# A change to a kernel

A Trainium2 kernel in raw Bass. Each change is traced through the code before it is run; then its result is given, and at the end why.

## The inputs

From the reference program:

~~~python
D_MODEL = 1024
BATCH = 1
SEQ = 1024
DEPTH = 2
N_EVEN = (DEPTH + 1) // 2
N_ODD = DEPTH // 2
MLA_HEADS = 8
MLA_NOPE = 64
MLA_ROPE = 32
MLA_V = 64
MLA_Q_RANK = 256
MLA_KV_RANK = 128
MLA_WIDTH = MLA_HEADS * MLA_V
ROPE_BASE = 10000.0
Q_BLOCK = 128
S5_WIDTH = 256
S5_GROUP = 16
S5_GROUPS = S5_WIDTH // S5_GROUP
S5_STATE = 64
DT_MIN = 1e-3
DT_MAX = 1e-1
GLA_HEADS = 4
GLA_KEY_WIDTH = D_MODEL // 2
GLA_WIDTH = D_MODEL
GLA_DK = GLA_KEY_WIDTH // GLA_HEADS
GLA_DV = GLA_WIDTH // GLA_HEADS
GLA_GATE_RANK = 16
GLA_GATE_NORM = 16.0
GLA_CHUNK = 64
EVEN_SPLITS = (MLA_Q_RANK, MLA_KV_RANK, MLA_ROPE, MLA_WIDTH, S5_WIDTH, S5_WIDTH)
EVEN_IN = sum(EVEN_SPLITS)
EVEN_MIX = MLA_WIDTH + S5_WIDTH
ODD_SPLITS = (GLA_KEY_WIDTH, GLA_KEY_WIDTH, GLA_WIDTH, GLA_GATE_RANK, GLA_WIDTH)
ODD_IN = sum(ODD_SPLITS)
ODD_MIX = GLA_WIDTH
DEEPNORM_ALPHA = (2 * DEPTH) ** 0.25
DEEPNORM_BETA = (8 * DEPTH) ** -0.25
LN_EPS = 1e-5
RMS_EPS = 1e-6
~~~

The reference program's inputs, by name, type and shape:

~~~text
x: float32 [1, 1024, 1024]
positions: int32 [1, 1024]
ln_g: float32 [2, 1024]
ln_b: float32 [2, 1024]
even_w_in: float32 [1, 1024, 1440]
mla_q_norm: float32 [1, 256]
mla_kv_norm: float32 [1, 128]
mla_w_uq: float32 [1, 256, 768]
mla_w_ukv: float32 [1, 128, 1024]
s5_a_re: float32 [1, 16, 64]
s5_a_im: float32 [1, 16, 64]
s5_log_dt: float32 [1, 16]
s5_b_re: float32 [1, 16, 64, 16]
s5_b_im: float32 [1, 16, 64, 16]
s5_c_re: float32 [1, 16, 16, 64]
s5_c_im: float32 [1, 16, 16, 64]
s5_d: float32 [1, 256]
s5_w_glu: float32 [1, 256, 256]
s5_b_glu: float32 [1, 256]
even_w_out: float32 [1, 768, 1024]
odd_w_in: float32 [1, 1024, 3088]
gla_w_gk2: float32 [1, 16, 512]
gla_b_gk: float32 [1, 512]
gla_g_norm: float32 [1, 256]
odd_w_out: float32 [1, 1024, 1024]
~~~

## The kernel

This version passes the check below. Parts that the changes do not touch are left out, as marked.

~~~python
import math
from collections import defaultdict
from contextlib import ExitStack
import concourse.bass as bass
from concourse import mybir
import numpy as np
F32 = mybir.dt.float32
BF16 = mybir.dt.bfloat16
F32R = mybir.dt.float32r
I32 = mybir.dt.int32
ALU = mybir.AluOpType
ACT = mybir.ActivationFunctionType
AX_X = mybir.AxisListType.X
P = 128
# ... lines 15 to 18 left out
    first = 6.28125
# ... lines 20 to 30 left out
        before = {self.last_on[b] for b in banks if b in self.last_on}
# ... lines 32 to 34 left out
    def bank(self, job):
        return self.jobs[job][0][0]
    def full(self, job):
        return self.sems[self.jobs[job][0]][0]
    def free(self, job):
        return self.sems[self.jobs[job][0]][1]
    def claim(self, pe, job):
        for old in self.jobs[job][2]:
            pe.wait_ge(self.free(old), self.jobs[old][1])
    def filled(self, engine, job):
        engine.wait_ge(self.full(job), self.jobs[job][1])
    def drained(self, engine, job):
        engine.wait_ge(self.free(job), self.jobs[job][1])
class Steps:
    def __init__(self, engine, own, plan):
        self.engine, self.own, self.plan = engine, own, plan
        self.counts, self.last = defaultdict(int), None
    def __call__(self, ins, signal=None):
# ... lines 53 to 57 left out
    def frees(self, ins, job):
        ins.then_inc(self.plan.free(job), 1)
        self.last = (self.plan.free(job), self.plan.jobs[job][1])
        self.settle()
    def settle(self):
        self.engine.wait_ge(*self.last)
def hybrid_trunk(nc, x, x_cols, ln_g, ln_b, even_w_in, pos_cols, vec_cols, s5_rows, s5_skip, mla_w_uq,
                 mla_w_ukv, s5_w_glu, even_w_out, odd_w_in, gla_w_gk2, odd_w_out, out):
    S, D = x.shape[1:]
    NT, KD = S // P, D // P
    RQ, RKV = mla_w_uq.shape[1], mla_w_ukv.shape[1]
    H, NOPE, ROPE, VD = 8, 64, 32, 64
    HALF, QK = ROPE // 2, NOPE + ROPE
    GS, G = s5_skip.shape
    NS = P // 2
    W5 = G * GS
    LC = P // GS
    NC5 = S // LC
    MIX = H * VD + W5
    NA = RQ + RKV + ROPE
    GH, GDK, GDV, GC = 4, 128, 256, 64
    GKW, GW, GR = GH * GDK, GH * GDV, gla_w_gk2.shape[0] // 6
# ... lines 80 to 83 left out
    w_in0, w_in1 = even_w_in[0], odd_w_in[0]
    c_g0 = NA
    c_u = c_g0 + H * VD
    c_gs = c_u + W5
    c_gk = 2 * GKW + GW
    c_end0 = c_gs + W5
    with ExitStack() as ctx:
        def sem(name):
            return ctx.enter_context(nc.semaphore(name))
        base = (nc.sbuf_base + 31) // 32 * 32
        def at(name, offset, shape, dt=F32):
            return nc.alloc_sbuf_tensor_at(name, shape, dt, offset=base + offset * 4)
        cursor = [0]
        def own(name, shape, dt=F32):
# ... lines 98 to 107 left out
        norm_w, gla_c = vecs[:, 0:3], vecs[:, 3:11]
# ... lines 109 to 118 left out
        gk2 = own("gk2", [6 * GR, GKW])
        o = cursor[0]
# ... lines 121 to 126 stand in the diff
        RC = RB + KD * c_end0
        RD = RC + 8192
        def split_pair(name, offset, shape):
            size = int(np.prod(shape[1:]))
            return (at(name + "_raw", offset, shape), at(name + "_hi", offset + size, shape, F32R),
                    at(name + "_lo", offset, shape, F32R))
# ... lines 133 to 152 left out
        wg0 = [split_pair(f"wg0_{s}", RB + (4096 + 1024 * s) % 7168, [P, 512]) for s in range(7)]
        wa = [split_pair(f"wa{s}", D3 + 2 * NA * s, [P, NA]) for s in range(3)]
        wu = [split_pair(f"wu{s}", D6 + 512 * s, [P, W5]) for s in range(4)]
        wgs = [split_pair(f"wgs{s}", D3 + 512 * s, [P, W5]) for s in range(4)]
# ... lines 157 to 166 left out
        NTAB = LC + 1 + NC5
# ... lines 168 to 171 left out
        for name, shape, dt in (
            ("rows", [P, 3 * G + 4 * G * GS], F32), ("dts", [P, 3, G], F32), ("dti", [P, G], I32),
            ("par", [P, 2, G], F32),
            ("exi", [P, G * (LC + 1)], I32), ("Dt", [GS, G], F32), ("DD", [GS, G, GS], F32),
            ("u_rows", [P, 2, LC, NC5], F32),
        ):
# ... lines 178 to 196 left out
        YT = at("YT", RB + 7424, [P, 2, S])
# ... lines 198 to 213 left out
        x1T_hi = at("x1T_hi", RA, [P, KD, S], F32R)
        x1T_lo = at("x1T_lo", RC, [P, KD, S], F32R)
# ... lines 216 to 218 left out
        low_parts = at("low_parts", RB + 10240, [6 * GR, S], F32R)
        gk2_parts = at("gk2_parts", RD + 18944, [6 * GR, GKW], F32R)
        V1 = at("V1", RD, [P, NT, GW])
        SG = at("SG", RD + 8192, [P, NT, GW])
# ... lines 223 to 229 stand in the diff
        w_gk_raw = at("w_gk_raw", E2 + 4096, [P, KD, GR])
        w_gk = at("w_gk", E2 + 4096 + KD * GR, [P, KD, 2 * GR], F32R)
        ends = at("ends", E2 + 4096 + 3 * KD * GR, [P, GH, NCH])
        resets = at("resets", RD + 12288, [P, 512])
        two_ends = at("two_ends", E2 + 4096 + 3 * KD * GR + 64, [P, GH, NT])
        assert (E2 + 4096 + 3 * KD * GR + 96) * 4 <= nc.sbuf_usable_end - base
        w_out1 = (at("w_out1_raw", RC, [P, KD, D]), at("w_out1_hi", RA, [P, KD, D], F32R),
# ... lines 237 to 242 left out
        att = at("att", E2 + 1024, [P, 2, GH, P])
# ... lines 244 to 264 left out
        s5_m_set, s5_b_set, s5_nx_set, s5_n2_set = map(sem, ("s5_m_set", "s5_b_set", "s5_nx_set", "s5_n2_set"))
# ... lines 266 to 279 left out
        x1_stored = [sem(f"x1_stored{s}") for s in range(2)]
        x1_hi_set = sem("x1_hi_set")
# ... lines 282 to 304 stand in the diff
        u_chunks = u_dram.ap() if not isinstance(u_dram, bass.AP) else u_dram
        x1_rows = x1_dram.ap() if not isinstance(x1_dram, bass.AP) else x1_dram
        plan = PsumPlan(sem)
        turn, order = [0], list(range(8))
        def ring(*job):
            plan.give(job, order[turn[0] % 8])
            turn[0] += 1
# ... lines 312 to 344 left out
        for what, n in middle_steps():
# ... lines 346 to 392 left out
        for what, n in attention_steps():
# ... lines 394 to 426 left out
        for h in range(GH + 1):
            for m in range(2 * h, 2 * h + 2 if h < GH else 0):
                plan.give(("gate", m), 6 + m % 2)
            for m in range(max(1, 2 * h - 1), min(2 * h + 1, 2 * GH)):
# ... lines 431 to 440 stand in the diff
            yield "kT1", 0
            yield "at", 0
# ... lines 443 to 464 left out
        for what, n in gla_steps():
            if what in ("kT1", "at"):
                ring(what, n)
            else:
                ring({"o": "o1"}.get(what, what), n, 0)
                ring({"o": "o1"}.get(what, what), n, 1)
# ... lines 471 to 478 stand in the diff
            return psum[:, plan.bank(job), :]
        def squares(act, step, i):
            plan.drained(act, ("ina", i))
# ... lines 482 to 491 left out
        def copy_probs(engine, step, number, first, blocks):
# ... lines 493 to 495 left out
            dst, src = probT[:, number % 4, 0:blocks * P], bank("pt", number)[:, 0:blocks * P]
            ins = engine.activation(dst, src, ACT.Copy) if engine is nc.scalar else engine.tensor_copy(dst, src)
# ... lines 498 to 505 left out
        def y_turned(engine, step, m, n):
            plan.filled(engine, ("yT", m, n))
            dst = YT[:, m, :].rearrange("p (c t) -> p t c", t=LC)[:, 4 * n:4 * n + 4, :]
# ... lines 509 to 539 left out
        def matrix_part(engine, step, work_, q, dst, n, a, left, b, right, op, signal):
            g = slice(4 * q, 4 * q + 4)
            shape = [P, 4, n, GS]
# ... lines 543 to 550 left out
        def _(sp):
# ... lines 552 to 559 left out
            def slice_load(name, n):
                ring_ = slices[name]
                slot, (c, k) = n % len(ring_), divmod(n, KD)
# ... lines 563 to 570 stand in the diff
                    slice_load("gate0", k)
                for half in range(2 if k == 0 else 1):
                    s = slice(half * 512, (half + 1) * 512 if k == 0 else S)
# ... lines 574 to 583 left out
            await_slice(sp, "ina", KD - 1)
# ... lines 585 to 588 left out
            for m in range(2):
                for n in range(2):
                    plan.drained(sp, ("inu", m, n))
# ... lines 592 to 599 left out
            await_slice(sp, "gs", KD - 1)
# ... lines 601 to 607 left out
            for q in range(4):
                plan.drained(sp, ("K", q))
# ... lines 610 to 612 left out
            for i in range(NT):
                plan.drained(sp, ("cT", i))
# ... lines 615 to 622 left out
            sp.dma_start(w_gk_raw[:, :, :], weight_rows(w_in1, c_gk, c_gk + GR)).then_inc(wgk_loaded, 16)
            def wqk_load(h):
                for n in range(2):
                    sp.dma_start(wqk[h % 2][0][:, :, n, :],
                                 weight_rows(w_in1, n * GKW + h * P, n * GKW + (h + 1) * P)).then_inc(wqk_loaded[h % 2], 16)
            for q in range(4):
                plan.drained(sp, ("v", q))
# ... lines 630 to 638 left out
            for i in range(NT):
                if i >= 2:
                    plan.drained(sp, ("z0", i - 2, 1))
                sp.dma_start(x_res[:, i % 2, :], x[0, i * P:(i + 1) * P, :]).then_inc(xres_loaded[i % 2], 16)
                if i == 1:
                    sp.wait_ge(gated, NT)
                    for n, w in enumerate((ln_g, ln_b)):
                        sp.dma_start(ln_gb[:, n, :], w[0:1, :].partition_broadcast(P)).then_inc(ln0_loaded, 16)
                if i >= 2:
                    sp.wait_ge(x1_set, 2 * (i - 1))
                    sp.dma_start(x1_rows[(i - 2) * P:(i - 1) * P, :], zn[:, i % 2, :]).then_inc(x1_stored[i % 2], 16)
# ... lines 650 to 683 stand in the diff
                if i >= LAG:
                    j = i - LAG
# ... lines 686 to 697 stand in the diff
            step(pool.memset(ident[:, :], 0.0))
            step(pool.affine_select(out=ident[:, :], in_=ident[:, :], compare_op=ALU.not_equal, fill=1.0,
                                    base=0, pattern=[[-1, P]], channel_multiplier=1), ident_set)
# ... lines 701 to 713 left out
            step(pool.affine_select(out=ident_b[:, :], in_=ident_b[:, :], compare_op=ALU.not_equal, fill=1.0,
                                    base=0, pattern=[[-1, P]], channel_multiplier=1))
# ... lines 716 to 734 left out
            def split(raw, hi, lo, signal):
                step(pool.tensor_copy(hi, raw))
                step(pool.tensor_tensor(lo, raw, hi.bitcast(F32), ALU.subtract), signal)
# ... lines 738 to 742 left out
            for i in range(NT):
                plan.drained(pool, ("q", i, 0))
                plan.drained(pool, ("q", i, 1))
# ... lines 746 to 750 left out
                    w_out0_split_slice(i - 1, 0, 48)
            def wqk_split_head(h):
# ... lines 753 to 762 stand in the diff
            pool.wait_ge(wgk_loaded, 16)
            split(w_gk_raw[:, :, :], w_gk[:, :, 0:GR], w_gk[:, :, GR:2 * GR], wgk_split)
            wqk_split_head(0)
            pool.wait_ge(ln0_loaded, 32)
            for i in range(NT):
# ... lines 768 to 772 left out
                if i == 1:
                    pool.wait_ge(small_loaded, 16 * 3)
                    step(pool.tensor_copy(gk2_parts[:, :], gk2[:, :]))
# ... lines 776 to 788 stand in the diff
                if i >= 2:
                    plan.filled(pool, ("at", i - 2))
                first, second = slice(2 * i * GC, (2 * i + 1) * GC), slice((2 * i + 1) * GC, (2 * i + 2) * GC)
# ... lines 792 to 796 left out
            pool.wait_ge(ln1_loaded, 32)
            for i in range(NT + LAG):
# ... lines 799 to 805 stand in the diff
                    for c, decays in enumerate((ends[:, :, 2 * i - 1:2 * i], two_ends[:, :, i:i + 1])):
                        step(pool.tensor_tensor(QS[:, i % 2, :, c * GC:(c + 1) * GC],
# ... lines 808 to 817 left out
        def _(act):
            step = Steps(act, act_step, plan)
            def slice_hi(name, n):
                ring_ = slices[name]
                act.wait_ge(slice_loaded[name][n % len(ring_)], 16 * (n // len(ring_) + 1))
                raw, hi, _ = ring_[n % len(ring_)]
# ... lines 824 to 922 left out
            def mix_hi_tile(i):
                cols = slice(i * P, (i + 1) * P)
                plan.drained(act, ("OT", i))
# ... lines 926 to 960 left out
            for h in range(GH + 1):
# ... lines 962 to 971 left out
                if h:
                    act.wait_ge(scanned, 2 * h)
                    if h >= 2:
                        act.wait_ge(qk_set, 2 * h - 2)
                    step(act.activation(dec[:, :, 0, :], cum[:, :, :], ACT.Exp, scale=1.0 / 16))
                    step(act.activation(dec[:, :, 1, :], cum[:, :, :], ACT.Exp, scale=-1.0 / 16), decay_set)
                if h < GH:
# ... lines 979 to 1001 stand in the diff
                    if i >= 2:
                        plan.filled(act, ("ks", i - 2, 1))
                    step.frees(act.activation(kTok[:, i % 2, :, :], bank("kT1", i).rearrange("p (h d) -> p h d", h=GH),
                                              ACT.Copy), ("kT1", i))
                elif what == "o":
# ... lines 1007 to 1011 left out
                            step.settle()
                    r = 36 + 4 * (i % 2)
# ... lines 1014 to 1021 stand in the diff
                        if half == 0:
                            y1t_free(act, i)
# ... lines 1024 to 1030 left out
        def _(vec):
# ... lines 1032 to 1175 left out
                step.frees(vec.tensor_copy(cqkv[:, i, :], bank("ina", i)[:, 0:NA]), ("ina", i))
# ... lines 1177 to 1275 left out
            for what, n in attention_steps():
# ... lines 1277 to 1287 left out
                elif what == "av" and heads[n][1] == H - 1:
                    i = heads[n][0]
                    plan.filled(vec, ("o", i))
                    plan.drained(vec, ("s", n))
# ... lines 1292 to 1315 left out
                    step.frees(vec.tensor_tensor(x1T_lo[at_], bank("x1T", j, half).rearrange("p (k t) -> p k t", k=4),
                                                 x1T_hi[at_].bitcast(F32), ALU.subtract), ("x1T", j, half))
# ... lines 1318 to 1321 left out
            for h in range(GH + 1):
# ... lines 1323 to 1330 left out
                    step.frees(vec.tensor_tensor(KI[:, h - 1, s], bank("k1", m), dec[:, n, 1, :], ALU.mult),
                               ("k1", m))
                    step(vec.tensor_copy(ends[:, h - 1, 8 * n:8 * n + 8],
                                         dec[:, n, 0, :].rearrange("p (c t) -> p c t", t=GC)[:, :, GC - 1]), qk_set)
                for n in range(2 if h < GH else 0):
                    vec.wait_ge(soft_set, h + 1)
                    z = zb[:, n, :]
                    serial(vec.scalar_tensor_tensor(z, z, 0.0, soft[:, n, :], ALU.min, ALU.subtract))
# ... lines 1339 to 1351 stand in the diff
                    if i >= 2:
                        plan.filled(vec, ("o1", i - 2, 1))
                    step.frees(vec.copy_predicated(att[:, i % 2, :, :], tile_tri[:, :, :],
                                                   bank("at", i).rearrange("p (h c) -> p h c", h=GH)), ("at", i))
                elif what == "ks":
                    for hp in range(2):
                        plan.filled(vec, ("ks", i, hp))
                        for j in range(2):
                            h = 2 * hp + j
                            src = bank("ks", i, hp)[:, j * GDV:(j + 1) * GDV]
                            if i == 0:
                                ins = vec.tensor_copy(state[:, 0, h, :], src)
                            else:
                                ins = vec.scalar_tensor_tensor(state[:, i % 2, h, :], state[:, (i - 1) % 2, h, :],
# ... lines 1366 to 1371 left out
                elif what == "o":
                    vec.wait_ge(ms_set, i + 1)
                    serial(vec.reciprocal(stat[:, 44:48], stat[:, 36 + 4 * (i % 2):40 + 4 * (i % 2)]))
                    for hp in range(2):
                        for j in range(2):
                            h = 2 * hp + j
                            s = slice(h * GDV, (h + 1) * GDV)
                            ins = vec.scalar_tensor_tensor(SG[:, i, s], bank("o1", i, hp)[:, j * GDV:(j + 1) * GDV],
                                                           stat[:, 44 + h:45 + h], SG[:, i, s], ALU.mult, ALU.mult)
                            if j:
                                step.frees(ins, ("o1", i, hp))
# ... lines 1383 to 1390 stand in the diff
                        ks = slice(4 * half, 4 * half + 4)
                        hi, lo = Y1T[y1t_slot(i)]
                        step.frees(vec.tensor_tensor(lo[:, ks, :],
                                                     bank("yT1", i, half).rearrange("p (k t) -> p k t", k=4),
                                                     hi[:, ks, :].bitcast(F32), ALU.subtract), ("yT1", i, half))
                elif what == "z1":
                    vec.wait_ge(x1_back[i % 4], 16 * (i // 4 + 1))
                    layer_norm(SG[:, i, :], V1[:, i, :], "z1", i, NT + i)
                    if i == NT - 1:
                        vec.wait_ge(ln1_loaded, 32)
# ... lines 1401 to 1404 left out
        def _(pe):
            def group(job, out, pairs, last=True):
                for k, (lhsT, rhs) in enumerate(pairs):
                    mm = pe.matmul(out, lhsT, rhs, start=(k == 0), stop=(k == len(pairs) - 1))
                if last:
                    mm.then_inc(plan.full(job), 1)
            def turned(job, blocks, identity=ident):
                plan.claim(pe, job)
                for k, (block_in, rows) in enumerate(blocks):
                    cols = block_in.shape[0]
                    mm = pe.transpose(bank(*job)[0:rows, k * P:k * P + cols], block_in, identity[0:cols, 0:cols])
                mm.then_inc(plan.full(job), 1)
            def split_pairs(pairs):
                return [pair for (a_hi, a_lo), (b_hi, b_lo) in pairs
                        for pair in ((a_hi, b_hi), (a_hi, b_lo), (a_lo, b_hi))]
            pe.wait_ge(ident_set, 1)
            def by_slices(name, chunks, products):
                ring_ = slices[name]
                for c in range(chunks):
                    for k in range(KD):
                        n = c * KD + k
                        pe.wait_ge(slice_split[name], n + 1)
                        claimed = set()
                        for job, c0, c1, last, pairs in products(c, k, [w_[:, :] for w_ in ring_[n % len(ring_)][1:]]):
                            if k == 0 and job not in claimed:
                                plan.claim(pe, job)
                                claimed.add(job)
                            pairs = split_pairs([pairs])
                            for j, (lhsT, rhs) in enumerate(pairs):
                                mm = pe.matmul(bank(*job)[:, c0:c1], lhsT, rhs, start=(k == 0 and j == 0 and c0 == 0),
                                               stop=(k == KD - 1 and j == len(pairs) - 1), skip_group_check=True)
                            if k == KD - 1 and last:
                                mm.then_inc(plan.full(job), 1)
                        if k < KD - 1:
                            mm.then_inc(slice_used[name], 1)
# ... lines 1440 to 1453 left out
            by_slices("gate0", 1, gate_tiles)
            by_slices("ina", 1, token_tiles("ina", NA))
# ... lines 1456 to 1577 left out
            for what, n in attention_steps():
# ... lines 1579 to 1587 left out
                elif what == "pt":
                    plan.drained(pe, ("s", n))
# ... lines 1590 to 1593 left out
                elif what == "av":
# ... lines 1595 to 1598 left out
                    for number, first, blocks in pt_jobs[i, h]:
                        plan.drained(pe, ("pt", number))
# ... lines 1601 to 1605 left out
                    mm.then_inc(plan.full(("o", i)) if h == H - 1 else pv_done, 1)
# ... lines 1607 to 1621 left out
            def gate_z(m):
                h, n = m // 2, m % 2
                plan.drained(pe, ("gk", n))
# ... lines 1625 to 1634 left out
            for i in range(NT // 2):
                for half in range(2):
                    plan.drained(pe, ("x1T", i, half))
# ... lines 1638 to 1642 left out
            for i in range(NT // 2, NT):
                for half in range(2):
                    plan.drained(pe, ("x1T", i, half))
            low_rank(1)
            pe.wait_ge(gk2_split, 1)
            for h in range(GH + 1):
                for m in range(2 * h, 2 * h + 2 if h < GH else 0):
# ... lines 1650 to 1662 stand in the diff
                    turned(("kT1", i), [(KS[i % 2][:, h, :], P) for h in range(GH)])
                elif what == "at":
                    plan.claim(pe, ("at", i))
                    for h in range(GH):
                        for c, keys in enumerate((KI[:, h, i * P:(i + 1) * P], KS[i % 2][:, h, :])):
                            c0 = c * GC
                            group(("at", i), bank("at", i)[:, h * P + c0:h * P + c0 + GC],
                                  [(keys, QD[:, h, i * P + c0:i * P + c0 + GC])], last=(h == GH - 1 and c == 1))
                elif what == "ks":
                    plan.drained(pe, ("kT1", i))
# ... lines 1673 to 1678 left out
                elif what == "o":
                    plan.drained(pe, ("at", i))
                    if i:
                        plan.drained(pe, ("ks", i - 1, 0))
                        plan.drained(pe, ("ks", i - 1, 1))
# ... lines 1684 to 1691 left out
                elif what == "yT1":
                    plan.drained(pe, ("o1", i, 0))
                    plan.drained(pe, ("o1", i, 1))
                    for half in range(2):
# ... lines 1696 to 1702 stand in the diff
                        plan.claim(pe, ("z1", i, n))
                        group(("z1", i, n), bank("z1", i, n),
                              split_pairs([([y[:, k, :] for y in Y1T[y1t_slot(i)]],
# ... lines 1706 to 1744 left out
~~~

## The check

Each version is built for the chip and then run in the instruction-level simulator with its race detector on. The run must end, and the outputs must be finite and agree with the reference within bounds. A version can fail by a data race, a semaphore race, a deadlock, NaN or inf, wrong values, a read of memory that it has not written, or a refusal by the build. The simulator fills memory that was never written with NaN and refuses most reads of bytes that still belong to an earlier tile.

## Change 1, to the kernel above

~~~diff
--- before.py
+++ after.py
@@ -121,6 +121,7 @@
         rot = at("rot", o, [P, 3, 512])
         w_glu = at("w_glu", o + 1536, [P, 2, W5])
         ln_gb = at("ln_gb", o, [P, 2, D])
+        ln_at = o
         cursor[0] += 2048
         RA = cursor[0]
         RB = RA + KD * S
@@ -223,7 +224,16 @@
         E2 = RD + 16384
         wqk = [split_pair(f"wqk{s}", RD + (4096, 13824)[s], [P, KD, 2, P]) for s in range(2)]
         wv = [split_pair(f"wv{s}", RD + 8192 + 1024 * s, [P, 512]) for s in range(4)]
-        wg = [split_pair(f"wg{s}", RB + 8192 + 1024 * s, [P, 512]) for s in range(3)]
+        x1_hi_raw, x1_lo_raw = at("x1_hi_raw", RA, [P, KD, S]), at("x1_lo_raw", RC, [P, KD, S])
+        sum_raw = at("sum_raw", RD + 4096, [P, 4, 512])
+        s2_raw, s2_lo = at("s2_raw", RD + 6144, [P, 4, 512]), at("s2_lo", RD + 6144, [P, 4, 512], F32R)
+        s2_hi = at("s2_hi", RD + 12288, [P, 4, 512], F32R)
+        vg_at = [(E2 + 2048, E2 + 2560, E2 + 1024, E2 + 1536, E2, E2 + 512),
+                 (E2 + 3072, E2 + 3584, RB + 8192, RB + 8704, RB + 9216, RB + 9728),
+                 (RB + 10240, RB + 10752, ln_at, ln_at + 512, ln_at + 1024, ln_at + 1536)]
+        vg_raw = [[at(f"vg{s}_raw{j}", a, [P, 512]) for j, a in enumerate(slot[:4])] for s, slot in enumerate(vg_at)]
+        vg_hi = [at(f"vg{s}_hi", slot[4], [P, 512], F32R) for s, slot in enumerate(vg_at)]
+        vg_lo = [at(f"vg{s}_lo", slot[5], [P, 512], F32R) for s, slot in enumerate(vg_at)]
         zb = at("zb", RD + 17920, [P, 2, 512])
         soft = at("soft", RD + 12800, [P, 2, 512])
         cum = at("cum", RD + 19456, [P, 2, 512])
@@ -282,23 +292,29 @@
         wgk_loaded = sem("wgk_loaded")
         wqk_loaded = [sem(f"wqk_loaded{s}") for s in range(2)]
         wgk_split, wqk_split = sem("wgk_split"), sem("wqk_split")
-        slices = {"gate0": wg0, "ina": wa, "u": wu, "gs": wgs, "v1": wv, "g1": wg}
-        slice_cols = {"gate0": c_g0, "ina": 0, "u": c_u, "gs": c_gs, "v1": 2 * GKW, "g1": c_gk + GR}
+        slices = {"gate0": wg0, "ina": wa, "u": wu, "gs": wgs}
+        slice_cols = {"gate0": c_g0, "ina": 0, "u": c_u, "gs": c_gs}
         slice_hi_set = {name: sem(f"{name}_slice_hi_set") for name in ("gate0", "ina", "u", "gs")}
         slice_loaded = {name: [sem(f"{name}_slice_loaded{s}") for s in range(len(ring_))]
                         for name, ring_ in slices.items()}
         slice_split = {name: sem(f"{name}_slice_split") for name in slices}
         slice_used = {name: sem(f"{name}_slice_used") for name in slices}
+        v_first_loaded, v_first_split = sem("v_first_loaded"), sem("v_first_split")
+        vg_loaded = [sem(f"vg_loaded{s}") for s in range(3)]
+        vg_pool_sum, vg_vec_sum, vg_hi_set, vg_split, vg_used = map(
+            sem, ("vg_pool_sum", "vg_vec_sum", "vg_hi_set", "vg_split", "vg_used"))
+        s1_s3_set, s2_s4_set, rows_hi_set, rows_split = map(
+            sem, ("s1_s3_set", "s2_s4_set", "rows_hi_set", "rows_split"))
         soft_set, scanned, decay_set = sem("soft_set"), sem("scanned"), sem("decay_set")
         qk_set = sem("qk_set")
-        w_out1_loaded, ln1_loaded = [sem(f"w_out1_loaded{q}") for q in range(4)], sem("ln1_loaded")
+        w_out1_loaded, ln1_loaded = [sem(f"w_out1_loaded{q}") for q in range(3)], sem("ln1_loaded")
         w_out1_hi_set, w_out1_split = sem("w_out1_hi_set"), sem("w_out1_split")
         two_ends_set = sem("two_ends_set")
         ks_set, qs_set, ms_set = sem("ks_set"), sem("qs_set"), sem("ms_set")
         yT1_hi_set = sem("yT1_hi_set")
         x1_back = [sem(f"x1_back{s}") for s in range(4)]
         y_set, y_last_set = sem("y_set"), sem("y_last_set")
-        y_stored = [sem(f"y_stored{s}") for s in range(2)]
+        y_stored = sem("y_stored")
         psum = ctx.enter_context(nc.psum_tensor("psum", [P, 8, 512], F32))
         x1_dram = nc.dram_tensor("x1_scratch", [S, D], F32, kind="Internal")
         u_dram = nc.dram_tensor("u_scratch", [W5, LC, NC5], F32, kind="Internal")
@@ -431,10 +447,42 @@
                 plan.give(("q1", m), (2 * m + 1) % 6)
                 plan.give(("k1", m), (2 * m + 2) % 6)
         turn[0], order[:] = 0, [5, 0, 6, 7, 1, 2, 3, 4]
-        for what in ("v1", "g1"):
-            for c in range(2):
-                for i in range(NT):
-                    ring(what, c, i)
+        A11, A12, S2, S3, A22, S1, S4 = range(7)
+        PIECES = {A11: ((0, 0),), A12: ((1, 0),), S2: ((1, 1), (0, 1), (0, 0)), S3: ((1, 1), (0, 1)),
+                  A22: ((1, 0), (1, 1), (0, 1), (0, 0)), S1: ((0, 1), (0, 0)), S4: ((1, 1),)}
+        ADDS_TO = (A12, A22, S4)
+        NVG = 56
+        for product in range(7):
+            for name in ("v1", "g1"):
+                for t in range(4):
+                    ring(name, product, t)
+        def vg_slice(n):
+            step_, k = divmod(n, 4)
+            return step_ // 2, ("v1", "g1")[step_ % 2], k
+        def vg_pieces(n):
+            return PIECES[vg_slice(n)[0]]
+        def vg_landed(n):
+            return 16 * sum(len(vg_pieces(m)) for m in range(4, n + 1) if m % 3 == n % 3)
+        def vg_pool_sums(n):
+            return sum(len(vg_pieces(m)) >= 2 for m in range(n + 1))
+        def vg_vec_sums(n):
+            return sum(len(vg_pieces(m)) >= 3 for m in range(n + 1))
+        def vg_done(engine, n):
+            product, name, k = vg_slice(n)
+            if k == 3:
+                plan.filled(engine, (name, product, 3))
+            else:
+                engine.wait_ge(vg_used, n // 4 * 3 + k + 1)
+        first_rows, last_rows = slice(0, 512), slice(512, S)
+        row_parts = {A11: (slice(0, 4), first_rows), A12: (slice(4, 8), first_rows), S3: (slice(0, 4), last_rows),
+                     A22: (slice(4, 8), last_rows), S1: (slice(4, 8), first_rows), S4: (slice(0, 4), first_rows)}
+        def row_sum(product, k):
+            if product == S2:
+                return s2_raw[:, k, :], s2_hi[:, k, :], s2_lo[:, k, :]
+            ks, cols = row_parts[product]
+            raw = sum_raw[:, k, :] if product == S1 else x1_lo_raw[:, ks.start + k, cols]
+            return raw, x1T_hi[:, ks.start + k, cols], x1T_lo[:, ks.start + k, cols]
+        ROW_SUMS = (S2, S3, S1, S4)
         LAST = 5 * P
         LAG = 3
         def gla_steps():
@@ -471,8 +519,8 @@
         def await_slice(engine, name, n):
             c, k = divmod(n, KD)
             if k == KD - 1:
-                plan.filled(engine, {"u": ("inu", 1, 1), "gs": ("ings", 1, 1), "gate0": ("gate0", NT - 1), "ina": ("ina", NT - 1)}.get(
-                    name, (name, c, NT - 1)))
+                plan.filled(engine, {"u": ("inu", 1, 1), "gs": ("ings", 1, 1), "gate0": ("gate0", NT - 1),
+                                     "ina": ("ina", NT - 1)}[name])
             else:
                 engine.wait_ge(slice_used[name], c * (KD - 1) + k + 1)
         def bank(*job):
@@ -563,8 +611,8 @@
                 if n >= len(ring_):
                     await_slice(sp, name, n - len(ring_))
                 raw = ring_[slot][0]
-                c0, w = slice_cols[name] + c * 512, w_in1 if name in ("v1", "g1") else w_in0
-                sp.dma_start(raw[:, :], w[k * P:(k + 1) * P, c0:c0 + raw.shape[1]]).then_inc(
+                c0 = slice_cols[name] + c * 512
+                sp.dma_start(raw[:, :], w_in0[k * P:(k + 1) * P, c0:c0 + raw.shape[1]]).then_inc(
                     slice_loaded[name][slot], 16)
             for k in range(KD):
                 if k < 7:
@@ -650,34 +698,42 @@
             for i in range(NT - 2, NT):
                 sp.wait_ge(x1_set, 2 * (i + 1))
                 sp.dma_start(x1_rows[i * P:(i + 1) * P, :], zn[:, i % 2, :]).then_inc(x1_stored[i % 2], 16)
-            for n, w in enumerate((ln_g, ln_b)):
-                sp.dma_start(ln_gb[:, n, :], w[1:2, :].partition_broadcast(P)).then_inc(ln1_loaded, 16)
             plan.filled(sp, ("z0", NT - 1, 1))
             wqk_load(1)
             plan.drained(sp, ("z0", NT - 1, 1))
             for n in range(4):
-                slice_load("v1", n)
+                sp.dma_start(wv[n][0][:, :], w_in1[n * P:(n + 1) * P, 2 * GKW:2 * GKW + 512]).then_inc(v_first_loaded, 16)
             for h in range(2, GH):
                 plan.filled(sp, ("k1", 2 * (h - 2) + 1))
                 wqk_load(h)
-            for n in range(4, 2 * KD):
-                if n == 6:
-                    plan.filled(sp, ("k1", 2 * GH - 1))
-                    sp.wait_ge(qk_set, 2 * GH)
-                    for g in range(3):
-                        slice_load("g1", g)
-                slice_load("v1", n)
-            def w_out1_load(q):
-                await_slice(sp, "g1", KD + 2 * q + 1)
-                sp.dma_start(w_out1[0][:, 2 * q:2 * q + 2, :],
-                             odd_w_out[0].rearrange("(k p) n -> p k n", p=P)[:, 2 * q:2 * q + 2, :]).then_inc(
-                    w_out1_loaded[q], 16)
-            for n in range(3, 2 * KD):
-                slice_load("g1", n)
-                if n in (KD + 4, KD + 6):
-                    w_out1_load((n - KD - 4) // 2)
-            w_out1_load(2)
-            w_out1_load(3)
+            def vg_load(n):
+                if n >= 7:
+                    sp.wait_ge(vg_split, n - 6)
+                product, name, k = vg_slice(n)
+                base = {"v1": 2 * GKW, "g1": c_gk + GR}[name]
+                for j, (r, c) in enumerate(vg_pieces(n)):
+                    sp.dma_start(vg_raw[n % 3][j][:, :], w_in1[r * 512 + k * P:r * 512 + (k + 1) * P,
+                                                               base + c * 512:base + (c + 1) * 512]).then_inc(
+                        vg_loaded[n % 3], 16)
+            def w_out1_load(q, k0, n):
+                sp.dma_start(w_out1[0][:, k0:k0 + 4, n * 512:(n + 1) * 512],
+                             odd_w_out[0].rearrange("(k p) n -> p k n", p=P)[:, k0:k0 + 4, n * 512:(n + 1) * 512]
+                             ).then_inc(w_out1_loaded[q], 16)
+            plan.filled(sp, ("k1", 2 * GH - 1))
+            sp.wait_ge(qk_set, 2 * GH)
+            for n in range(4, NVG):
+                vg_load(n)
+                if n == 45:
+                    plan.filled(sp, ("g1", A22, 3))
+                    w_out1_load(0, 0, 1)
+                    w_out1_load(0, 4, 1)
+                if n == 53:
+                    plan.filled(sp, ("g1", S1, 3))
+                    w_out1_load(1, 4, 0)
+            plan.filled(sp, ("g1", S4, 3))
+            w_out1_load(2, 0, 0)
+            for n, w in enumerate((ln_g, ln_b)):
+                sp.dma_start(ln_gb[:, n, :], w[1:2, :].partition_broadcast(P)).then_inc(ln1_loaded, 16)
             for s in range(2):
                 sp.wait_ge(x1_stored[s], 16 * NT // 2)
             for i in range(NT + LAG):
@@ -686,12 +742,11 @@
                     if j == NT - 1:
                         sp.wait_ge(y_last_set, 1)
                     sp.wait_ge(y_set, j + 1)
-                    sp.dma_start(out[0, j * P:(j + 1) * P, :], SG[:, j, :]).then_inc(y_stored[j % 2], 16)
+                    sp.dma_start(out[0, j * P:(j + 1) * P, :], SG[:, j, :]).then_inc(y_stored, 16)
                 if i < NT:
                     plan.filled(sp, ("o1", i, 1))
                     sp.dma_start(V1[:, i, :], x1_rows[i * P:(i + 1) * P, :]).then_inc(x1_back[i % 4], 16)
-            for s in range(2):
-                sp.wait_ge(y_stored[s], 16 * NT // 2)
+            sp.wait_ge(y_stored, 16 * NT)
         @block.gpsimd
         def _(pool):
             step = Steps(pool, pool_step, plan)
@@ -753,10 +808,6 @@
                 pool.wait_ge(wqk_loaded[h % 2], 32 * (h // 2 + 1))
                 for k in range(0, KD, 4):
                     split(*(t[:, k:k + 4, :, :].rearrange("p k n c -> p k (n c)") for t in wqk[h % 2]), wqk_split)
-            def slice_split_at(name, n):
-                ring_ = slices[name]
-                pool.wait_ge(slice_loaded[name][n % len(ring_)], 16 * (n // len(ring_) + 1))
-                split(*(t[:, :] for t in ring_[n % len(ring_)]), slice_split[name])
             w_out0_split_slice(0, 1, 16)
             for k in range(4, 6):
                 w_out0_split_slice(k, 2, 32)
@@ -776,13 +827,32 @@
                     step(pool.tensor_tensor(gk2_parts[4 * GR:6 * GR, :], gk2[4 * GR:6 * GR, :],
                                             gk2_parts[4 * GR:6 * GR, :].bitcast(F32), ALU.subtract), gk2_split)
             wqk_split_head(1)
+            pool.wait_ge(v_first_loaded, 64)
             for n in range(4):
-                slice_split_at("v1", n)
+                split(*(t[:, :] for t in wv[n]), v_first_split)
             for h in range(2, GH):
                 wqk_split_head(h)
-            for name, first in (("v1", 4), ("g1", 0)):
-                for n in range(first, 2 * KD):
-                    slice_split_at(name, n)
+            plan.filled(pool, ("k1", 5))
+            upper, lower = (slice(None), slice(0, 4), last_rows), (slice(None), slice(4, 8), last_rows)
+            step(pool.tensor_tensor(sum_raw[:, :, :], x1_hi_raw[upper], x1_hi_raw[lower], ALU.add))
+            step(pool.tensor_tensor(s2_raw[:, :, :], x1_lo_raw[upper], x1_lo_raw[lower], ALU.add))
+            step(pool.tensor_tensor(sum_raw[:, :, :], sum_raw[:, :, :], s2_raw[:, :, :], ALU.add), s1_s3_set)
+            plan.filled(pool, ("k1", 2 * GH - 1))
+            corner = (slice(None), slice(0, 4), first_rows)
+            step(pool.tensor_tensor(x1_lo_raw[upper], x1_lo_raw[corner], x1_lo_raw[upper], ALU.subtract))
+            step(pool.tensor_tensor(x1_hi_raw[upper], x1_hi_raw[corner], x1_hi_raw[upper], ALU.subtract))
+            step(pool.tensor_tensor(x1_lo_raw[upper], x1_lo_raw[upper], x1_hi_raw[upper], ALU.add), s1_s3_set)
+            for n in range(4, NVG):
+                q, *p = [raw[:, :] for raw in vg_raw[n % 3]][:len(vg_pieces(n))]
+                if p:
+                    pool.wait_ge(vg_loaded[n % 3], vg_landed(n))
+                if len(p) == 1:
+                    step(pool.tensor_tensor(q, q, p[0], ALU.subtract), vg_pool_sum)
+                elif len(p) == 2:
+                    step(pool.tensor_tensor(p[0], p[0], p[1], ALU.subtract), vg_pool_sum)
+                elif len(p) == 3:
+                    step(pool.tensor_tensor(p[1], p[1], p[2], ALU.subtract))
+                    step(pool.tensor_tensor(p[0], p[0], p[1], ALU.subtract), vg_pool_sum)
             pool.wait_ge(two_ends_set, 1)
             plan.filled(pool, ("gate", 2 * GH - 1))
             def keys_at_end(i):
@@ -799,7 +869,7 @@
                 if i + 2 < NT:
                     keys_at_end(i + 2)
                 if i == 0:
-                    plan.filled(pool, ("g1", 1, NT - 1))
+                    plan.filled(pool, ("g1", S4, 3))
                 if 1 <= i < NT:
                     if i >= 3:
                         plan.filled(pool, ("o1", i - 2, 1))
@@ -979,23 +1049,55 @@
                     step(act.activation(soft[:, :, :], soft[:, :, :], ACT.Ln, bias=1.0), soft_set)
             for s in range(2):
                 act.wait_ge(x1_stored[s], 16 * NT // 2)
-            for c in range(2):
-                for i in range(NT):
-                    plan.filled(act, ("v1", c, i))
-                    step.frees(act.activation(V1[:, i, c * 512:(c + 1) * 512], bank("v1", c, i), ACT.Copy),
-                               ("v1", c, i))
-            def w_out1_hi(k):
-                act.wait_ge(w_out1_loaded[k // 2], 16)
-                step(act.activation(w_out1[1][:, k, :], w_out1[0][:, k, :], ACT.Copy,
+            def vg_round(n):
+                if n >= 7:
+                    vg_done(act, n - 3)
+                if len(vg_pieces(n)) == 1:
+                    act.wait_ge(vg_loaded[n % 3], vg_landed(n))
+                elif len(vg_pieces(n)) == 2:
+                    act.wait_ge(vg_pool_sum, vg_pool_sums(n))
+                else:
+                    act.wait_ge(vg_vec_sum, vg_vec_sums(n))
+                step(act.activation(vg_hi[n % 3][:, :], vg_raw[n % 3][0][:, :], ACT.Copy), vg_hi_set)
+            def rows_round(product, k):
+                if product == S2:
+                    act.wait_ge(s2_s4_set, k + 1)
+                elif product == S3:
+                    act.wait_ge(s1_s3_set, 2)
+                else:
+                    act.wait_ge(s2_s4_set, 8)
+                    plan.filled(act, ("g1", A12, 3))
+                raw, hi, _ = row_sum(product, k)
+                step(act.activation(hi, raw, ACT.Copy), rows_hi_set)
+            def product_out(name, product, t):
+                job, dst = (name, product, t), {"v1": V1, "g1": SG}[name]
+                if product in (A11, A12):
+                    plan.filled(act, job)
+                    cols = first_rows if product == A12 else last_rows
+                    step.frees(act.activation(dst[:, t, cols], bank(*job),
+                                              ACT.Silu if name == "g1" and product == A12 else ACT.Copy), job)
+                elif name == "g1" and product in (A22, S1, S4):
+                    plan.drained(act, job)
+                    z = {A22: SG[:, 4 + t, first_rows], S1: SG[:, 4 + t, last_rows], S4: SG[:, t, last_rows]}[product]
+                    step(act.activation(z, z, ACT.Silu))
+            def w_out1_hi(k, n):
+                act.wait_ge(w_out1_loaded[0 if n else 2 - k // 4], 32 if n else 16)
+                cols = slice(n * 512, (n + 1) * 512)
+                step(act.activation(w_out1[1][:, k, cols], w_out1[0][:, k, cols], ACT.Copy,
                                     scale=gla_c[:, 4 + k % 2:5 + k % 2]), w_out1_hi_set)
-            for c in range(2):
-                if c:
-                    for k in range(KD - 2):
-                        w_out1_hi(k)
-                for i in range(NT):
-                    plan.filled(act, ("g1", c, i))
-                    step.frees(act.activation(SG[:, i, c * 512:(c + 1) * 512], bank("g1", c, i), ACT.Silu),
-                               ("g1", c, i))
+            for tick in range(2, NVG + 4):
+                if tick + 2 < NVG:
+                    vg_round(tick + 2)
+                for first, product in ((8, S2), (17, S3), (21, S1), (25, S4)):
+                    if first <= tick < first + 4:
+                        rows_round(product, tick - first)
+                if tick >= 4:
+                    product, name, t = vg_slice(tick - 4)
+                    product_out(name, product, t)
+                if 48 <= tick < 56:
+                    w_out1_hi(tick - 48, 1)
+                if 56 <= tick < 60:
+                    w_out1_hi(tick - 52, 0)
             for what, i in gla_steps():
                 if what == "kT1":
                     plan.filled(act, ("kT1", i))
@@ -1014,8 +1116,8 @@
                     step(act.activation(stat[:, r:r + 4], stat[:, 32:36], ACT.Sqrt, bias=eps[:, 1:2], scale=1.0 / GDV),
                          ms_set)
                     if i == 0:
-                        w_out1_hi(KD - 2)
-                        w_out1_hi(KD - 1)
+                        for k in range(4):
+                            w_out1_hi(k, 0)
                 elif what == "yT1":
                     for half in range(2):
                         plan.filled(act, ("yT1", i, half))
@@ -1339,13 +1441,68 @@
                     step(vec.tensor_tensor_scan(cum[:, n, :], resets[:, :], z, 0.0, ALU.mult, ALU.add), scanned)
             step(vec.tensor_tensor(two_ends[:, :, 1:NT], ends[:, :, 1:NCH - 1:2], ends[:, :, 2:NCH:2], ALU.mult),
                  two_ends_set)
-            step(vec.memset(att[:, :, :, :], 0.0))
-            def w_out1_lo(k):
-                vec.wait_ge(w_out1_hi_set, k + 1)
-                step(vec.scalar_tensor_tensor(w_out1[2][:, k, :], w_out1[0][:, k, :], gla_c[:, 4 + k % 2:5 + k % 2],
-                                              w_out1[1][:, k, :].bitcast(F32), ALU.mult, ALU.subtract), w_out1_split)
-            for k in range(KD - 2):
-                w_out1_lo(k)
+            def w_out1_lo(number, k, n):
+                vec.wait_ge(w_out1_hi_set, number + 1)
+                cols = slice(n * 512, (n + 1) * 512)
+                step(vec.scalar_tensor_tensor(w_out1[2][:, k, cols], w_out1[0][:, k, cols], gla_c[:, 4 + k % 2:5 + k % 2],
+                                              w_out1[1][:, k, cols].bitcast(F32), ALU.mult, ALU.subtract), w_out1_split)
+            def vg_low(n):
+                vec.wait_ge(vg_hi_set, n - 3)
+                step(vec.tensor_tensor(vg_lo[n % 3][:, :], vg_raw[n % 3][0][:, :], vg_hi[n % 3][:, :].bitcast(F32),
+                                       ALU.subtract), vg_split)
+            def vg_sum(n):
+                if len(vg_pieces(n)) >= 3:
+                    vec.wait_ge(vg_pool_sum, vg_pool_sums(n))
+                    q, p = vg_raw[n % 3][0][:, :], vg_raw[n % 3][1][:, :]
+                    step(vec.tensor_tensor(q, q, p, ALU.subtract), vg_vec_sum)
+            def rows_low(product, k):
+                vec.wait_ge(rows_hi_set, 4 * ROW_SUMS.index(product) + k + 1)
+                raw, hi, lo = row_sum(product, k)
+                step(vec.tensor_tensor(lo, raw, hi.bitcast(F32), ALU.subtract), rows_split)
+            def product_sum(name, product, t):
+                job, dst = (name, product, t), {"v1": V1, "g1": SG}[name]
+                if product in (A11, A12):
+                    return
+                plan.filled(vec, job)
+                if product == S2:
+                    plan.drained(vec, (name, A11, t))
+                right, below = dst[:, t, last_rows], dst[:, 4 + t, last_rows]
+                out_, with_ = {S2: (right, right), S3: (below, right), A22: (dst[:, 4 + t, first_rows], right),
+                               S1: (below, below), S4: (right, right)}[product]
+                ins = vec.tensor_tensor(out_, with_, bank(*job), ALU.add)
+                step.frees(ins, job)
+            vec.wait_ge(s1_s3_set, 1)
+            for tick in range(NVG + 4):
+                if 4 <= tick + 2 < NVG:
+                    vg_low(tick + 2)
+                if 4 <= tick + 3 < NVG:
+                    vg_sum(tick + 3)
+                if tick < 4:
+                    k = tick
+                    step(vec.tensor_tensor(s2_raw[:, k, :], sum_raw[:, k, :], x1_hi_raw[:, k, first_rows], ALU.subtract))
+                    step(vec.tensor_tensor(s2_raw[:, k, :], s2_raw[:, k, :], x1_lo_raw[:, k, first_rows], ALU.subtract),
+                         s2_s4_set)
+                if 8 <= tick < 12:
+                    k = tick - 8
+                    if k == 0:
+                        plan.filled(vec, ("g1", A11, 3))
+                        vec.wait_ge(s1_s3_set, 2)
+                    s4 = x1_lo_raw[:, k, first_rows]
+                    step(vec.tensor_tensor(s4, x1_hi_raw[:, 4 + k, first_rows], s2_raw[:, k, :], ALU.subtract))
+                    step(vec.tensor_tensor(s4, s4, x1_lo_raw[:, 4 + k, first_rows], ALU.add), s2_s4_set)
+                for first, product in ((12, S2), (17, S3), (21, S1), (25, S4)):
+                    if first <= tick < first + 4:
+                        rows_low(product, tick - first)
+                if tick >= 4:
+                    product, name, t = vg_slice(tick - 4)
+                    product_sum(name, product, t)
+                if tick == 46:
+                    step(vec.memset(att[:, :, :, :], 0.0))
+                if 49 <= tick < 57:
+                    w_out1_lo(tick - 49, tick - 49, 1)
+                if 57 <= tick < 60:
+                    w_out1_lo(tick - 49, tick - 53, 0)
+            w_out1_lo(11, 7, 0)
             for what, i in gla_steps():
                 if what == "at":
                     plan.filled(vec, ("at", i))
@@ -1383,8 +1540,8 @@
                             else:
                                 step(ins)
                     if i == 0:
-                        w_out1_lo(KD - 2)
-                        w_out1_lo(KD - 1)
+                        for k in range(4):
+                            w_out1_lo(12 + k, k, 0)
                 elif what == "yT1":
                     for half in range(2):
                         vec.wait_ge(yT1_hi_set, 2 * i + half + 1)
@@ -1650,13 +1807,36 @@
                     gate_z(m)
                 for m in range(max(1, 2 * h - 1), min(2 * h + 1, 2 * GH)):
                     queries_keys(m)
-            for name in ("v1", "g1"):
-                by_slices(name, 2, lambda c, k, w: [((name, c, i), 0, 512, True,
-                                                     ([x_[:, k, i * P:(i + 1) * P] for x_ in x1T], w))
-                                                    for i in range(NT)])
-            for c in range(2):
-                for i in range(NT):
-                    plan.drained(pe, ("v1", c, i))
+            def values_gates(n):
+                product, name, k = vg_slice(n)
+                if n < 4:
+                    pe.wait_ge(v_first_split, n + 1)
+                    weights = [w[:, :] for w in wv[n][1:]]
+                else:
+                    pe.wait_ge(vg_split, n - 3)
+                    weights = [vg_hi[n % 3][:, :], vg_lo[n % 3][:, :]]
+                if product in ROW_SUMS:
+                    pe.wait_ge(rows_split, 4 * ROW_SUMS.index(product) + k + 1)
+                    rows_ = row_sum(product, k)[1:]
+                else:
+                    ks, cols = row_parts[product]
+                    rows_ = [x_[:, ks.start + k, cols] for x_ in x1T]
+                for t in range(4):
+                    job = (name, product, t)
+                    if k == 0:
+                        plan.claim(pe, job)
+                    pairs = split_pairs([([r[:, t * P:(t + 1) * P] for r in rows_], weights)])
+                    for j, (lhsT, rhs) in enumerate(pairs):
+                        mm = pe.matmul(bank(*job), lhsT, rhs, start=(k == 0 and j == 0 and product not in ADDS_TO),
+                                       stop=(k == 3 and j == len(pairs) - 1), skip_group_check=True)
+                    if k == 3:
+                        mm.then_inc(plan.full(job), 1)
+                if k < 3:
+                    mm.then_inc(vg_used, 1)
+            for n in range(NVG):
+                values_gates(n)
+            for t in range(4):
+                plan.drained(pe, ("v1", S4, t))
             for what, i in gla_steps():
                 if what == "kT1":
                     pe.wait_ge(ks_set, i + 1)
@@ -1696,7 +1876,7 @@
                         turned(("yT1", i, half), [(SG[:, i, k * P:(k + 1) * P], P) for k in range(4 * half, 4 * half + 4)])
                 elif what == "z1":
                     if i == 0:
-                        pe.wait_ge(w_out1_split, KD)
+                        pe.wait_ge(w_out1_split, 2 * KD)
                     plan.drained(pe, ("yT1", i, 0))
                     plan.drained(pe, ("yT1", i, 1))
                     for n in range(2):
~~~

### Trace

1. Hunks in order.
- `ln_at`: offset of `ln_gb`.
- `wg` removed; new names `x1_hi_raw` (RA), `x1_lo_raw` (RC), `sum_raw` (RD+4096), `s2_raw`/`s2_lo` (RD+6144), `s2_hi` (RD+12288), three `vg` slots.
- Semaphores: 13 removed, 14 added.
- PSUM plan: 7 products × 8 jobs; counting helpers.
- `await_slice`, `slice_load`: v1/g1 dropped.
- SP: `vg_load` 4..55, four `w_out1` loads, later ln1 load, one `y_stored`.
- Pool: row sums, weight sums, wait on ("g1", S4, 3).
- ACT and VectorE: tick loops, 16 half-row `w_out1` splits, `att` memset at tick 46.
- PE: `values_gates`; `w_out1_split` wait 16.

2. Does the algebra give the product? Weights: S2 gets B22−(B12−B11)=T2, S3 gets B22−B12, A22 gets B21−T2, S1 gets B12−B11. Rows: `sum_raw`=A21+A22, S3=A11−A21, S2=S1−A11, S4=A12−S2. `right`=A11B11+S2T2. `below`=`right`+S3T3, then +S1T1 gives C22. The A22 bank holds S3T3+A22(B21−T2); adding `right` gives C21. The S4 bank holds S1T1+S4B22; adding `right` gives C12. All four quadrants are right, and Silu runs only on finished ones.

3. Do the accumulating products find their partial sums? Eight jobs per product on a ring of 8 keep (name, t) on one bank: v1 on 5,0,6,7, g1 on 1,2,3,4. A12, A22 and S4 omit `start`. The Trainium skill, PSUM — Partial Sum Buffer, states that such a matmul adds where the written-bit is set and that only TensorE changes the bits. The previous product set them over all 512 columns, and `plan.claim` holds the write until the reader frees the bank.

4. Who writes `x1_hi_raw` and `x1_lo_raw`, under those names, before their first read? The bytes at RA are declared as `x1T_hi` and those at RC are written by `vec.tensor_tensor(x1T_lo[at_], ...)`. Both new names are separate tensors made by `at(...)`, so every write to them is in the diff.
- First access to `x1_hi_raw`: `pool.tensor_tensor(sum_raw[:, :, :], x1_hi_raw[upper], x1_hi_raw[lower], ALU.add)`, a read, straight after `plan.filled(pool, ("k1", 5))`.
- First access to `x1_lo_raw`: the next line, also a read.
- The first writes under these names come after ("k1", 7), and cover `upper` only. `lower`, `corner` and `x1_hi_raw[:, 4 + k, first_rows]` are read without any earlier write under the name.
- The printed passing code reads rounded data as `x1T_hi[at_].bitcast(F32)`, which is the same tensor. Its `split_pair` alias writes `lo` before anyone reads `lo`. Neither is a read through a fresh name.
- The timing is sound, since PE consumed x1T before filling ("k1", 5). The ownership is not: the bytes still belong to `x1T_hi` and `x1T_lo`, and the check states that the simulator refuses such a read. This happens on every schedule.

5. Weight ring counts. n=4: slot 1, one piece, `vg_landed`=16. n=7: slot 1, SP waits `vg_split`≥1 (low part of n=4, last reader of raw0), landed 32. n=16: slot 1, three pieces, landed 16·(4+3)=112; `vg_pool_sums`=1, `vg_vec_sums`=1. n=55: SP waits 49, PE waits 52, which is the total of 52 increments. Each wait on `vg_loaded` equals everything issued on that slot, so no partial count can meet it. `vg_round(7)` waits `vg_done(4)`: `vg_used`≥4, which n=0,1,2,4 supply.

6. Can the tick loops lock? ACT at tick T needs PE slice T−1. PE slice n with k=0 claims jobs freed at ticks n−4..n−1, which need only slices up to n−2. VectorE tick 8 waits ("g1", A11, 3), slice 7, whose split came at tick 5. PE n=16 needs `rows_split`≥1 from tick 12, n=24 needs 5 from tick 17, n=40 needs 9, n=48 needs 13. ACT tick 21 needs slice 15 and `s2_s4_set`≥8 from tick 11. Every edge points to an earlier tick.

7. In-place row sums. `s2_raw` is read for S4 at ticks 8..11 and overwritten as `s2_lo` at ticks 12..15, in VectorE order behind `rows_hi_set`. VectorE overwrites the corner of RC only after ("g1", A11, 3) and `s1_s3_set`≥2. ACT overwrites A12's place after ("g1", A12, 3) and `s2_s4_set`≥8. Those waits cover PE, Pool and VectorE readers.

8. Overlaps in RD. `sum_raw` lies on `wqk[0]`, last used by head 2, closed by ("k1", 5). V1 tiles 4..7 lie on `sum_raw` and `s2_raw`; the first write is at tick 28, after the `sum_raw` reads of ticks 21..24 and after PE slices 16..23. `s2_hi` (12288..14336) covers `resets`, `soft` and the start of `wqk[1]`; ACT reaches tick 8 after `vg_loaded`, which follows ("k1", 7) and `qk_set`≥8. SG tiles 0..3 lie on `wv`, written after slice 7 fills.

9. Other slot overlaps. `att` at E2+1024 is raw2 and raw3 of slot 0, last used at n=39; the memset at tick 46 follows. `ln_gb` is reloaded after ("g1", S4, 3), when slot 2 (last n=53) is finished. Pool ends its sums at n=47 and runs `keys_at_end` while slices up to 55 are still in flight; the offsets of `KS`, `QS` and `kTok` are left out, so this overlap is not decided.

10. `w_out1`. Columns 512.. load after ("g1", A22, 3), rows 4..7 of columns 0..511 after S1, rows 0..3 after S4, matching the last PE readers of each RC block. ACT waits semaphore 0 for 32, index 2−1=1 for k=4..7 and index 2 for k=0..3. Split numbers run 0..7, 8..10, 11, 12..15: 16 increments for the wait of 16. `y_stored` is waited only at 128, its total.

11. Legality. Pool operands are all SBUF and F32; each VectorE add has one PSUM input; all new offsets lie inside space already used. The semaphore count grows by one and the total cannot be formed from the printed lines.

12. Weighing. Algebra, counts and ordering close. The certain fault is step 4: Pool's first row sum reads RA through `x1_hi_raw`, a name nothing has written, and it precedes the whole tick phase. A semaphore-limit refusal at build or a `KS` race in step 9 is only possible and rests on omitted lines. The forecast is a refused read at the `sum_raw` addition.

Verdict before the run: it reads memory that it has not written, or goes out of bounds (chance of passing: 24 in 100).

### Result

The version read memory that it had not written, or went out of bounds.

~~~text
RuntimeError: Attempt to read data for sbuf tensor x1_hi_raw_231 (id: 188) accessed memory that's potentially conflicting with
  - x1T_hi_204 (line 95, 
~~~

## Trying a fix

Step 4 found this: x1_hi_raw_231 (id 188) is the reader, x1T_hi_204 (line 95; cut after it) the writer of RA. The repair reads original rows through `x1T_hi` and `x1T_lo` as F32; row sums keep their raw names. VectorE's reads have the same slip.

~~~diff
--- before.py
+++ after.py
@@ -835,11 +835,13 @@
             plan.filled(pool, ("k1", 5))
             upper, lower = (slice(None), slice(0, 4), last_rows), (slice(None), slice(4, 8), last_rows)
-            step(pool.tensor_tensor(sum_raw[:, :, :], x1_hi_raw[upper], x1_hi_raw[lower], ALU.add))
-            step(pool.tensor_tensor(s2_raw[:, :, :], x1_lo_raw[upper], x1_lo_raw[lower], ALU.add))
+            step(pool.tensor_tensor(sum_raw[:, :, :], x1T_hi[upper].bitcast(F32), x1T_hi[lower].bitcast(F32), ALU.add))
+            step(pool.tensor_tensor(s2_raw[:, :, :], x1T_lo[upper].bitcast(F32), x1T_lo[lower].bitcast(F32), ALU.add))
             step(pool.tensor_tensor(sum_raw[:, :, :], sum_raw[:, :, :], s2_raw[:, :, :], ALU.add), s1_s3_set)
             plan.filled(pool, ("k1", 2 * GH - 1))
             corner = (slice(None), slice(0, 4), first_rows)
-            step(pool.tensor_tensor(x1_lo_raw[upper], x1_lo_raw[corner], x1_lo_raw[upper], ALU.subtract))
-            step(pool.tensor_tensor(x1_hi_raw[upper], x1_hi_raw[corner], x1_hi_raw[upper], ALU.subtract))
+            step(pool.tensor_tensor(x1_lo_raw[upper], x1T_lo[corner].bitcast(F32), x1T_lo[upper].bitcast(F32),
+                                    ALU.subtract))
+            step(pool.tensor_tensor(x1_hi_raw[upper], x1T_hi[corner].bitcast(F32), x1T_hi[upper].bitcast(F32),
+                                    ALU.subtract))
             step(pool.tensor_tensor(x1_lo_raw[upper], x1_lo_raw[upper], x1_hi_raw[upper], ALU.add), s1_s3_set)
             for n in range(4, NVG):
@@ -1480,6 +1482,8 @@
                 if tick < 4:
                     k = tick
-                    step(vec.tensor_tensor(s2_raw[:, k, :], sum_raw[:, k, :], x1_hi_raw[:, k, first_rows], ALU.subtract))
-                    step(vec.tensor_tensor(s2_raw[:, k, :], s2_raw[:, k, :], x1_lo_raw[:, k, first_rows], ALU.subtract),
+                    step(vec.tensor_tensor(s2_raw[:, k, :], sum_raw[:, k, :], x1T_hi[:, k, first_rows].bitcast(F32),
+                                           ALU.subtract))
+                    step(vec.tensor_tensor(s2_raw[:, k, :], s2_raw[:, k, :], x1T_lo[:, k, first_rows].bitcast(F32),
+                                           ALU.subtract),
                          s2_s4_set)
                 if 8 <= tick < 12:
@@ -1489,6 +1493,7 @@
                         vec.wait_ge(s1_s3_set, 2)
                     s4 = x1_lo_raw[:, k, first_rows]
-                    step(vec.tensor_tensor(s4, x1_hi_raw[:, 4 + k, first_rows], s2_raw[:, k, :], ALU.subtract))
-                    step(vec.tensor_tensor(s4, s4, x1_lo_raw[:, 4 + k, first_rows], ALU.add), s2_s4_set)
+                    step(vec.tensor_tensor(s4, x1T_hi[:, 4 + k, first_rows].bitcast(F32), s2_raw[:, k, :],
+                                           ALU.subtract))
+                    step(vec.tensor_tensor(s4, s4, x1T_lo[:, 4 + k, first_rows].bitcast(F32), ALU.add), s2_s4_set)
                 for first, product in ((12, S2), (17, S3), (21, S1), (25, S4)):
                     if first <= tick < first + 4:
~~~

Each read now uses the name that last wrote its bytes: original rows through `x1T_hi` and `x1T_lo`, the differences through the raw names after their first writes. No count, offset or wait changes. The remaining risks are a fault in the tick phase hidden so far, an overlap with `KS` or `QS` whose offsets are left out, and coarse ownership of the interleaved column halves. A pass is the likelier outcome. Chance of passing: 77 in 100.

The patched version passed the check.

The run confirms that no read is refused any more and that no other fault stood behind it; it does not test the three hunks one by one, and the patched version was not run on a chip. The patch quiets the ownership check only: the same F32 bytes reach the same instructions under the same waits. Nothing of the change is given up. The forecast's doubt about `KS` and `QS` rested on left-out offsets.

## Why change 1 failed

The rule comes from the check, not from a skill page: the simulator refuses most reads of bytes that still belong to an earlier tensor. Before the change, the printed code read these bytes as F32 only through their owner, with `x1T_hi[at_].bitcast(F32)`. By the code both names give the same bytes, and PE waits until every ("x1T", i, half) job is drained before it fills ("k1", 5), so only the checker objects.

The trace in hindsight. Step 4 decided it: it listed the writers of each new name and found a read first. One reason in it is wrong: "PE consumed x1T before filling ("k1", 5)". PE goes on reading `x1T` in `queries_keys` and in `values_gates`. The first row sums are safe because the data is complete by then and they write only to `sum_raw` and `s2_raw`.

Step 6 ends with "Every edge points to an earlier tick", which is false. VectorE's `vg_low` waits for the `vg_hi_set` that ACT raises in the same tick, `rows_low` for S3, S1 and S4 waits for ACT's `rows_round` of the same tick, and ACT's `plan.drained(act, job)` for A22, S1 and S4 waits for VectorE's `step.frees` of the same tick. Each engine's order inside a tick leaves no cycle, so the step's conclusion stands.

Step 11 is too broad as well: Pool's `split` of `wv` writes F32R tensors, and VectorE's add into `s4` has no PSUM input. None of this affects the outcome.

The patched version leaves the semaphores and `keys_at_end` untouched. Its pass settles the semaphore-limit doubt for the build and, for the simulator only, the overlap that step 9 left open.

Step 8 omitted SG tiles 4 and 5 over `s2_hi`; their first write, at tick 32, follows PE slice 23.

To carry over. When a change declares a second tensor with `at(...)` over bytes that another tensor wrote, check that every region read under the new name was first written under it; older data is read through its owner, with `.bitcast` where the type differs.
